# A change to a kernel

A Trainium2 kernel in raw Bass. Each change is traced through the code before it is run; then its result is given, and at the end why.

## The inputs

From the reference program:

~~~python
D_MODEL = 1024
BATCH = 1
SEQ = 512
DEPTH = 1
GRID_W = 64
CTX_LEN = 256
RET_HEADS = 4
RET_DK = 128
RET_DV = 128
RET_CHUNK = 128
WIN_HEADS = 8
WIN_KV_HEADS = 2
WIN_HEAD_DIM = 64
WINDOW = 128
WIN_BLOCK = 128
NA_HEADS = 8
NA_HEAD_DIM = 64
NA_ROWS_MAX = 8
NA_COLS = 16
N_EXPERTS = 16
EXPERT_HIDDEN = 1024
CAPACITY_FACTOR = 2
N_BRANCHES = 3
N_MOD = 6
ROPE_BASE = 10000.0
EPS = 1e-6
NEG_INF = -1e30
RET_QK = RET_HEADS * RET_DK
RET_V = RET_HEADS * RET_DV
WIN_Q = WIN_HEADS * WIN_HEAD_DIM
WIN_KV = WIN_KV_HEADS * WIN_HEAD_DIM
NA_W = NA_HEADS * NA_HEAD_DIM
IN_SPLITS = (('q_r', RET_QK), ('k_r', RET_QK), ('v_r', RET_V), ('g_r', RET_V),
             ('q_w', WIN_Q), ('k_w', WIN_KV), ('v_w', WIN_KV),
             ('q_n', NA_W), ('k_n', NA_W), ('v_n', NA_W),
             ('gates', N_BRANCHES * D_MODEL))
IN_COLS = 2 * RET_QK + 2 * RET_V + WIN_Q + 2 * WIN_KV + 3 * NA_W + N_BRANCHES * D_MODEL
KV_NAMES = ('k_r', 'v_r', 'k_w', 'v_w', 'k_n', 'v_n')
def setup_inputs(seed=0):
    out = dict(first_inputs(seed))
    for name, value in second_inputs(seed + 1).items():
        if name != "x":
            out[name + "_2"] = value
    return out
def setup_inputs(seed=0):
    import zlib
    import numpy as np
    out = dict(_drawn_inputs(seed))
    spreads = {}
    factors = {'b_mod': 2.985,
     'g_mix': 7.649,
     'g_ffn': 7.759,
     'ret_gn': 8.0,
     'win_sink': 8.0,
     'na_rpb': 8.0,
     'mla_q_norm_2': 8.0,
     'mla_kv_norm_2': 6.026,
     'gla_af_b_2': 5.416,
     'gla_ab_b_2': 5.725,
     'pool_scale_2': 4.481,
     'gla_af_w2_2': 3.973,
     'gla_ab_w2_2': 3.941,
     'gla_norm_2': 4.794}
    for name, (base, spread) in spreads.items():
        noise = np.random.default_rng([zlib.crc32(name.encode()), seed]).standard_normal(out[name].shape)
        drawn = base * np.exp(spread * noise) if base else spread * noise
        out[name] = jnp.asarray(drawn.astype(out[name].dtype))
    for name, factor in factors.items():
        out[name] = (out[name] * factor).astype(out[name].dtype)
    return out
~~~

## The kernel

This version passes the check below. Parts that the changes do not touch are left out, as marked.

~~~python
import concourse.bass as bass
from concourse import mybir
from contextlib import ExitStack
import numpy as np
P = 128
D = 1024
KT = D // P
CTX, SEQ = 256, 512
TOK = CTX + SEQ
TT = TOK // P
EPS = 1e-6
NE, CAP, FF = 16, 64, 1024
PAIRS = NE // 2
# ... lines 14 to 25 left out
LAYERS = (0, 1)
# ... lines 27 to 31 left out
def stream_plan():
    def cols(w, lead, name, c0, n):
        return [((name, t), w, lead, None, np.arange(c0 + t * P, c0 + t * P + P)) for t in range(n)]
# ... lines 35 to 40 left out
    def mod2(l, b):
# ... lines 42 to 55 left out
        for b, w, rows in ((0, "w_ret", None), (1, "w_win", win_rows), (2, "w_na", None)):
# ... lines 57 to 126 left out
ARENA = 53184 - 2 * KT * TOK - NSLOT * UNIT - 4096 - NPAR - NCONST - 520
def constants():
# ... lines 129 to 143 left out
    flip = np.zeros((P, P), f)
# ... lines 145 to 172 left out
    for g, w in enumerate((2, 4, 8, 16)):
        for n, off in ((CTX, 0), (SEQ, CTX)):
            tt = np.arange(n)
# ... lines 176 to 184 left out
def program(nc, dram, scratch, out):
# ... lines 186 to 188 left out
    AXX = mybir.AxisListType.X
    plan = [p[0] for p in stream_plan()]
    rounds = padded_tiles(len(plan)) // (NSLOT * 2)
    with ExitStack() as ctx:
        def sbuf(name, cols):
            return ctx.enter_context(nc.sbuf_tensor(name, [P, cols], f32))
        with nc.sbuf_tensor("residual", [P, KT * TOK], f32) as R, nc.sbuf_tensor("hidden", [P, KT * TOK], f32) as H:
            R3, H3 = (a[:, :].rearrange("p (k t) -> p k t", k=KT) for a in (R, H))
        Hhi, Hlo = (ctx.enter_context(nc.sbuf_tensor(n, [P, KT * TOK], f32r))[:, :].rearrange("p (k t) -> p k t", k=KT)
# ... lines 198 to 207 left out
        with nc.sbuf_tensor("arena", [P, ARENA], f32) as arena:
            pass
        arena_parts = ctx.enter_context(nc.sbuf_tensor("arena_parts", [P, ARENA], f32r))
        small = sbuf("small", 520)
        psum = ctx.enter_context(nc.psum_tensor("psum", [P, 8 * 512], f32))
        sems = {}
        def sem(name):
            if name not in sems:
                sems[name] = ctx.enter_context(nc.semaphore(name))
            return sems[name]
        psum_free = [sem(f"psum_free{i}") for i in range(3)]
        loaded = [sem(f"weights_loaded{i}") for i in range(NSLOT)]
        psum_full = sem("psum_full")
        group_no = {}
        def cols(*name):
            g = group_no[name]
            return psum[:, (g % 3) * 1024:(g % 3) * 1024 + 1024]
# ... lines 225 to 230 left out
        def area(at, n):
            assert at + n <= ARENA, (at, n, ARENA)
            return arena[:, at:at + n]
        def split(ap, **kw):
            (k, v), = kw.items()
            return ap.rearrange(f"p ({k} n) -> p {k} n", **kw)
# ... lines 237 to 250 left out
        cond2 = split(small[:, 136:152], a=KT)
# ... lines 252 to 262 left out
        m16 = small[:, 352:356]
        s16 = small[:, 356:360]
        r16 = small[:, 360:364]
        top8 = small[:, 364:372]
        aff = split(small[:, 372:436], a=4)
        posn = split(small[:, 436:500], a=4)
# ... lines 269 to 272 left out
        class Eng:
# ... lines 274 to 276 left out
            def at(self, value, key):
                return value if self.it is None else self.it * self.per.get(key, 0) + value
            def next(self, name, n=1):
                self.seen[name] = self.seen.get(name, 0) + n
                return sem(name), self.at(self.seen[name], name)
            def upto(self, name, total):
                self.seen[name] = max(total, self.seen.get(name, 0))
                return sem(name), self.at(total, name)
            def sig(self, name, n=1):
                self.made[name] = self.made.get(name, 0) + n
                self.last = (sem(name), self.made[name], name)
                return sem(name), n
            def read(self, *name):
                g = group_no[name]
                self.last = (psum_free[g % 3], g // 3 + 1, "slot")
                return psum_free[g % 3], 1
            def own(self):
                s, v, key = self.last
                return s, self.at(v, key)
            def written(self, *name):
                return psum_full, self.at(group_no[name] + 1, "groups")
            def taken(self, *name):
                g = group_no[name]
                return psum_free[g % 3], self.at(g // 3 + 1, "slot")
            def begin(self, it, per):
                self.it, self.per, self.start = it, per, (dict(self.seen), dict(self.made))
            def end(self, turns):
                seen, made = self.start
# ... lines 305 to 356 left out
        def branch_whole(key, b, t):
            return branch_low(key, b, t, arena)
        def branch_high(key, b, t):
            n = TOK if key == ("l", 0) else SEQ
# ... lines 361 to 363 left out
            return arena_parts[:, at:at + n]
# ... lines 365 to 371 left out
        modB = [split(Pm("bmod2" + str(l)), a=24) for l in LAYERS]
        modRow = {("mod1", b): area(D * b if b < 2 else RET + 19200, D) for b in range(6)}
        modRow.update({(("mod2", 0), 0): area(WIN + 10496, D), (("mod2", 0), 1): area(AT2, D),
                       (("mod2", 0), 2): area(RET + 19200, D)})
        modRow.update({(("mod2", 1), b): area(D * b, D) for b in range(3)})
        nSq = split(area(ARENA - 4 * TOK, 3 * TOK), a=3)
        nRs = area(ARENA - TOK, TOK)
        def attn_area(at):
# ... lines 380 to 390 stand in the diff
        eWR = split(area(XP + 20480, 128), a=KT)
        eA = area(XP + 20608, 512)
        eW = split(area(XP + 21120, 1024), a=2)
        eM = area(XP + 22144, 512)
        eC = area(XP + 22656, 512)
# ... lines 396 to 442 left out
        def _(pe):
            E = Eng(pe, "pe")
            state = dict(g=0, tile=0, owed=0, ended=0, token=0)
            def group(*name):
                g = state["g"]
                group_no[name] = g
                state["g"] += 1
                if g >= 3:
                    pe.wait_ge(psum_free[g % 3], E.at(g // 3, "slot"))
                return psum[:, (g % 3) * 1024:(g % 3) * 1024 + 1024]
            def mm(o, lhsT, rhs, start, stop):
                return nc.tensor.matmul(o, lhsT, rhs, start=start, stop=stop)
            def flip(o, a):
                return nc.tensor.transpose(o, a, C("ident")[0:a.shape[0], 0:a.shape[0]])
            def refill(ins):
                if state["owed"]:
                    ins.then_inc(sem("weights_used"), state["owed"])
# ... lines 460 to 485 left out
            def weight_parts(*name):
# ... lines 487 to 489 left out
                pe.wait_ge(sem("tile_split"), i + 1)
                return parts[:, i % 2, 0, :], parts[:, i % 2, 1, :]
            def project_tile(tile, name, chunks, first=False, src=(Hhi, Hlo), ready="hidden_ready"):
                hi, lo = weight_parts(*tile)
                ps = group(*name)
                for k in range(KT):
                    if first:
                        pe.wait_ge(*E.next(ready))
# ... lines 498 to 506 left out
            def project_tokens(tiles, name):
                ps = [group(*name, p) for p in range(TT // 2)]
                for i, tile in enumerate(tiles):
# ... lines 510 to 521 left out
                    if i < len(tiles) - 1:
                        ins.then_inc(sem("token_tile_used"), 1)
                        state["token"] += 1
                        split_reader.append((sem("token_tile_used"), state["token"]))
# ... lines 526 to 528 left out
            def modulation_sums(name, b, c):
                ps = group(name, "row", b)
                for k in range(KT):
                    w = weights((name, b), k)
                    for g in range(4):
                        ins = mm(ps[32 * g:32 * g + 2, 0:256], c[:, k, :], w[:, g * 256:(g + 1) * 256],
                                 k == 0, k == KT - 1)
                        if g == 0:
                            refill(ins)
                    done()
                ins.then_inc(psum_full, 1)
# ... lines 540 to 613 left out
            def branch_product(key, b, g, hi, lo):
                ps = group("branch", key, b, g)
                for t in range(4):
                    y_hi, y_lo = branch_high(key, b, t), branch_low(key, b, t)
                    half = (384,) * 2 if y_hi.shape[1] == TOK else (512,)
# ... lines 619 to 645 left out
            def w_out(key, tiles, chunks):
                for f in range(KT):
                    project_tile(tiles(f), ("out", key, f), chunks, first=f == 0, src=(mHi, mLo),
                                 ready="merged_parts")
# ... lines 650 to 750 left out
            modulation_sums(("mod2", 0), 1, cond2)
# ... lines 752 to 758 left out
            modulation_turn(("mod2", 0), 1)
            def na_score(ps, t, hh, qi):
# ... lines 761 to 763 left out
                return [(ps[:, 0:512], q, k[:, CTX:TOK], True, False),
                        (ps[:, 0:512], C("flip"), nB[:, 2 * t + hh, a0 * 64:(a0 + 8) * 64], False, True),
                        (ps[:, 512:768], q, k[:, 0:CTX], True, True)]
            attention("na", na_score,
                      lambda t, hh, kt: nV[:, kt, (2 * t + hh) * 64:(2 * t + hh) * 64 + 64], attn_area(AT2))
            for n in ("win", "na"):
                pe.wait_ge(*E.taken("O", n, 3))
            pe.wait_ge(*E.next("retention_ready", 4))
# ... lines 772 to 796 stand in the diff
            for tt in range(4):
# ... lines 798 to 819 stand in the diff
                for k in range(KT):
                    for e in range(2):
                        w = weights((kind, j, e), k)
                        before(e, k)
                        for half in range(2):
                            ins = mm(ps[e * 64:e * 64 + 64, half * 512:(half + 1) * 512],
                                     src[:, k, e * 64:(e + 1) * 64], w[:, half * 512:(half + 1) * 512],
                                     k == 0, k == KT - 1)
                            if half == 0:
                                refill(ins)
                        done()
                        if (e, k) == (1, KT - 1):
                            ins.then_inc(psum_full, 1)
                        after(e, k)
# ... lines 834 to 878 stand in the diff
                ins.then_inc(psum_full, 1)
            assert state["owed"] == 1 and state["tile"] % 2 == 0, state
            assert state["ended"] == state["tile"]
# ... lines 882 to 888 stand in the diff
            state["g"] += 6 * (turns - 1)
            state["tile"] += 48 * (turns - 1)
            state["ended"] = state["tile"]
            pair("last", PAIRS - 1, PAIRS - 1, None)
            pe.wait_ge(*E.taken("last", "exp_down"))
            for q in range(4):
# ... lines 895 to 902 stand in the diff
                own = ALL if l == 0 else IMG
                statistics(("pre", l), range(TT))
                for t in range(2):
                    project_tile((("gq", l), t), ("gq", l, t), own, first=t == 0)
                for t in range(2):
# ... lines 908 to 912 left out
                for d in range(2):
                    for t in range(2):
                        ps = group("decay", l, d, t)
                        for ci, (c0, n) in enumerate(ALL):
                            ins = mm(ps[:, ci * 512:ci * 512 + n], w2[32 * d:32 * d + 16, t * P:(t + 1) * P],
# ... lines 918 to 920 left out
                for t in range(2):
                    if l == 0:
                        modulation_sums(("mod2", 1), t, cond2)
                    project_tile((("mq", l), t), ("mq", l, t), own)
                if l == 0:
                    modulation_sums(("mod2", 1), 2, cond2)
# ... lines 927 to 1052 left out
        def _(act):
# ... lines 1054 to 1104 left out
            def shift_in(mod, col, chunks, parted=True):
                for k in range(KT):
# ... lines 1107 to 1115 left out
                    act_(Hhi[:, k, :], H3[:, k, :], ACT.Copy).then_inc(*E.sig("hidden_high"))
            def evac(name, dst, chunks=None, n=None, func=ACT.Copy, rows=(0, P), ahead=False, **kw):
                if ahead:
                    high()
                act.wait_ge(*E.written(*name))
                ps = cols(*name)[rows[0]:rows[1], :]
                src = ps[:, 0:n] if chunks is None else bank_view(ps, chunks)
                act_(dst, src, func, **kw).then_inc(*E.read(*name))
            def attention(name, pw, sink=False, before=None):
# ... lines 1125 to 1127 left out
                def exps(i):
                    t, hh, qi = us[i]
                    L, _ = spans(name, qi)
                    col = (t % 2) * 8 + qi * 2 + hh
                    act.wait_ge(*E.next("negmax_ready"))
                    if sink:
                        h = t + 4 * hh
                        act_(esink[:, col:col + 1], negmax[:, col:col + 1], ACT.Exp,
                             bias=Pm("sink")[:, h:h + 1])
# ... lines 1137 to 1142 left out
                    act_(pP[:, i % 2, 0:L + CTX], ps[:, 512 - L:768], ACT.Exp,
                                bias=negmax[:, col:col + 1], accum_out=sums[:, col:col + 1]).then_inc(*E.read("S", name, i))
                exps(0)
                for i in range(len(us)):
                    if i + 1 < len(us):
                        exps(i + 1)
                    if i % 2:
# ... lines 1150 to 1154 left out
                        act_(pT[:, i % 2, 0:n], ps[:, 0:n], ACT.Copy).then_inc(*E.read("T", name, i))
            def gates(key, chunks):
# ... lines 1157 to 1175 left out
                for k in range(KT):
                    act_(mHi[:, k, v], mMG[:, k, v], ACT.Copy).then_inc(*E.sig("merged_high"))
            act.wait_ge(*E.next("params_loaded", 16))
            act_(cond.rearrange("p a b -> p (a b)"), Pm("cond"), ACT.Silu).then_inc(*E.sig("cond_ready"))
            act_(cond2.rearrange("p a b -> p (a b)"), Pm("cond2"), ACT.Silu).then_inc(*E.sig("cond2_ready"))
            act_(lt1, Pm("decay"), ACT.Abs).then_inc(*E.sig("act_step"))
            act.wait_ge(*E.own())
            act_(lt2, lt1, ACT.Exp, scale=-1.0).then_inc(*E.sig("act_step"))
            act.wait_ge(*E.own())
            act_(lt1, lt2, ACT.Ln, bias=1.0).then_inc(*E.sig("decay_ln"))
# ... lines 1186 to 1200 left out
            for h in range(4):
                act.wait_ge(*E.next("exponent_ready"))
                e = rE if h % 2 == 0 else YC[:, 0:DW]
                act_(e, e, ACT.Exp).then_inc(*E.sig("decay_ready"))
# ... lines 1205 to 1215 left out
            act_(tick[:, 0:1], C("eps"), ACT.Copy).then_inc(*E.sig("act_stage_done"))
# ... lines 1217 to 1226 left out
            act_(tick[:, 0:1], C("eps"), ACT.Copy).then_inc(*E.sig("act_stage_done"))
            for t in range(4):
# ... lines 1229 to 1231 left out
                act_(nQ[0:64, t, :], ps[0:64, 0:SEQ], ACT.Copy, scale=0.125)
                act_(nQb[64:128, t, :], ps[64:128, 0:SEQ], ACT.Copy, scale=0.125).then_inc(*E.read("q_n", t))
            for t in range(4):
                evac(("k_n", t), tok_view(nK[:, t, :], ALL), ALL, ahead=True)
            token_evac(("v_n",), nV)
            modulation_rows(("mod2", 0), 1)
# ... lines 1238 to 1242 left out
            act_(tick[:, 0:1], C("eps"), ACT.Copy).then_inc(*E.sig("act_stage_done"))
# ... lines 1244 to 1250 left out
                act.wait_ge(*E.next("residual_ready"))
                square(R3, k, img)
            root("ffn", pick_tokens(2, 4))
            shift_in(modA, 24, IMG, parted=False)
            act.wait_ge(*E.own())
# ... lines 1256 to 1283 stand in the diff
                own = ALL if l == 0 else IMG
                view = (lambda a: a) if l == 0 else img
                if l == 0:
                    act.wait_ge(*E.next("ctx2_loaded", 16))
                    squares(R3, before=lambda k: act.wait_ge(*E.next("residual_ready")))
# ... lines 1289 to 1294 left out
                shift_in(modB[l], 0, ALL)
                for t in range(2):
                    evac(("gq", l, t), tok_view(gQ[:, t, :], own), own, scale=0.125, ahead=True)
                for t in range(2):
                    evac(("gk", l, t), tok_view(gK[:, t, :], ALL), ALL, ahead=True)
                token_evac(("gv", l), gV)
                evac(("small", l), tok_view(gSM, ALL), ALL, ahead=True)
                for d in range(2):
                    for t in range(2):
                        act.wait_ge(*E.written("decay", l, d, t))
                        ps = cols("decay", l, d, t)
                        bias = Pm(("afb", "abb")[d] + str(l))[:, t:t + 1]
                        act_(tok_view(gT1[:, 2 * d + t, :], ALL), bank_view(ps, ALL), ACT.Abs, bias=bias)\
# ... lines 1308 to 1310 left out
                act_(flat, flat, ACT.Exp, scale=-1.0).then_inc(*E.sig("act_step"))
                act.wait_ge(*E.own())
                act_(flat, flat, ACT.Ln, bias=1.0).then_inc(*E.sig("gla_ln"))
# ... lines 1314 to 1317 left out
                last = gB.rearrange("p a (c n) -> p (a c) n", n=P)[:, :, P - 1:P]
# ... lines 1319 to 1326 left out
                act_(flat, flat, ACT.Exp, scale=1.0 / 16).then_inc(*E.sig("key_decays"))
# ... lines 1328 to 1340 left out
                for c in OWN_CHUNKS[l]:
# ... lines 1342 to 1347 left out
                    act_(y, src, ACT.Copy).then_inc(*E.read("Y", l, c))
# ... lines 1349 to 1358 left out
                act_(tick[:, 0:1], C("eps"), ACT.Copy).then_inc(*E.sig("act_stage_done"))
                act.wait_ge(*E.next("dve_stage_done"))
                act.wait_ge(*E.next("pool_stage_done"))
                act_(mKR[64:96, :], gSM[64:96, :], ACT.Copy).then_inc(*E.sig("rope_key_ready"))
# ... lines 1363 to 1380 left out
                act_(tick[:, 0:1], C("eps"), ACT.Copy).then_inc(*E.sig("act_stage_done"))
# ... lines 1382 to 1390 left out
                for g in range(4):
# ... lines 1392 to 1397 left out
                    if l == 0:
                        act_(pX[:, x0 + 8:x0 + 8 + CTX], ps[:, 0:CTX], ACT.Copy)
                        act_(pX[:, x0 + 280:x0 + 408], ps[:, CTX:384], ACT.Copy)
                        act_(pX[:, x0 + 408:x0 + 792], ps[:, 512:896], ACT.Copy).then_inc(*E.read("px", l, g))
                    else:
                        act_(pX[:, x0 + 280:x0 + 792], ps[:, 0:SEQ], ACT.Copy).then_inc(*E.read("px", l, g))
# ... lines 1404 to 1412 left out
        def _(dve):
            E = Eng(dve, "dve")
            V = nc.vector
            stt, tt_, ts_ = V.scalar_tensor_tensor, V.tensor_tensor, V.tensor_scalar
            def add_square(k, view=lambda a: a):
                dve.wait_ge(*E.next("squares_ready", 1 if k > 1 else 2))
                dve.wait_ge(*E.own())
                tt_(view(nRs), view(nRs), view(nSq[:, (k - 1) % 3, :]), ALU.add).then_inc(*E.sig("squares_added"))
# ... lines 1421 to 1472 left out
            def attention(name, pw, y, col0, sink=False):
# ... lines 1474 to 1476 left out
                def maxes(i):
                    t, hh, qi = us[i]
                    L, _ = spans(name, qi)
# ... lines 1480 to 1530 left out
            def merge(key, chunks):
# ... lines 1532 to 1536 left out
                for f in range(0, KT, 2):
                    for b in range(3):
                        for g in (f, f + 1):
# ... lines 1540 to 1548 left out
                            if b:
                                ins = tt_(o, o, to, ALU.add)
                                if b == 1:
                                    ins.then_inc(*E.sig("dve_step"))
# ... lines 1553 to 1556 left out
                for k in range(KT):
                    dve.wait_ge(*E.next("merged_high"))
                    tt_(mLo[:, k, v], mMG[:, k, v], mHi[:, k, v], ALU.subtract).then_inc(*E.sig("merged_parts"))
            def modulation_add(name, b, mod, bias):
                dve.wait_ge(*E.written(name, "column", b))
                ps = cols(name, "column", b)
                tt_(mod[:, 8 * b:8 * b + 8, :], split(ps[:, 0:16], a=8), split(Pm(bias)[:, 16 * b:16 * b + 16], a=8),
                    ALU.add).then_inc(*E.read(name, "column", b))
                dve.wait_ge(*E.taken(name, "column", b))
            def gained(gm, mod, gain):
                stt(gm, mod[:, 8:16, :], 1.0, split(Pm(gain), a=KT), ALU.add, ALU.mult).then_inc(*E.sig("dve_step"))
# ... lines 1568 to 1572 left out
            ts_(lt2, Pm("decay"), 0.0, None, ALU.min).then_inc(*E.sig("dve_step"))
            dve.wait_ge(*E.own())
            tt_(lg, lt2, lt1, ALU.subtract).then_inc(*E.sig("dve_step"))
            dve.wait_ge(*E.own())
            ts_(lg[:, 4:8], lg[:, 4:8], -1.0, None, ALU.mult).then_inc(*E.sig("dve_step"))
# ... lines 1578 to 1590 left out
            def exponents(h):
# ... lines 1592 to 1595 left out
                ts_(e, rDist, 0.0, lg[:, h:h + 1], ALU.max, ALU.mult).then_inc(*E.sig("dve_step"))
                dve.wait_ge(*E.own())
                tt_(e, e, x2, ALU.add).then_inc(*E.sig("exponent_ready"))
            exponents(0)
            for h in range(4):
# ... lines 1601 to 1608 left out
                ins.then_inc(*E.sig("dve_step"))
                dve.wait_ge(*E.own())
                for pr in range(3):
# ... lines 1612 to 1621 left out
                    ins.then_inc(*E.read("rS", h, pr))
                if h:
                    modulation_add("mod1", 1 + h, modA, "bmod")
            for h in range(4):
                dve.wait_ge(*E.written("rmean", h))
                ps = cols("rmean", h)
                stt(A3[:, h, :], ps[:, 0:512], -1.0 / P, A3[:, h, :], ALU.mult, ALU.add).then_inc(*E.read("rmean", h))
            modulation_add("mod1", 5, modA, "bmod")
            stt(gmF.rearrange("p (a b) -> p a b", b=1), modA[:, 32:40, 0:1], 1.0,
                       Pm("gffn").rearrange("p (a b) -> p a b", b=1), ALU.add, ALU.mult).then_inc(*E.sig("dve_step"))
# ... lines 1632 to 1635 left out
            ts_(by_head(var), by_head(ps[:, 0:4 * TT]), 1.0 / P, EPS, ALU.mult, ALU.add)\
                .then_inc(*E.read("stat", "ret"))
            dve.wait_ge(*E.next("std_ready"))
            V.reciprocal(by_head(rstd), by_head(rstd)).then_inc(*E.sig("rstd_ready"))
            for h in range(4):
                dve.wait_ge(*E.written("rstd", ("ret", h)))
                ps = cols("rstd", ("ret", h))
                stt(A3[:, h, :], A3[:, h, :], Pm("retgn")[:, h:h + 1], ps[:, 0:SEQ], ALU.mult, ALU.mult)\
                    .then_inc(*E.read("rstd", ("ret", h)))
                dve.wait_ge(*E.taken("rstd", ("ret", h)))
                dve.wait_ge(*E.taken("g_r", h))
                tt_(A3[:, h, :], A3[:, h, :], rSG[:, h, :], ALU.mult).then_inc(*E.sig("retention_ready"))
# ... lines 1648 to 1655 left out
            dve.wait_ge(sem("rotated"), E.made["rotated"])
            V.tensor_copy(wKb[64:128, :], wK[64:128, :]).then_inc(*E.sig("dve_step"))
# ... lines 1658 to 1665 left out
            modulation_add(("mod2", 0), 1, modB[0], "bmod20")
# ... lines 1667 to 1674 left out
            for f in range(KT):
                dve.wait_ge(*E.written("out", 0, f))
                ps = cols("out", 0, f)
                stt(R3[:, f, CTX:TOK], ps[:, 0:SEQ], modA[:, 16 + f, 0:1], R3[:, f, CTX:TOK],
                           ALU.mult, ALU.add).then_inc(*E.read("out", 0, f))
# ... lines 1680 to 1682 left out
                    add_square(f - 1, img)
            add_square(KT - 1, img)
            inverse_std("ffn", 2, 4, D)
            scale_in("ffn", lambda k, c: gmF[:, k:k + 1])
            dve.wait_ge(*E.own())
# ... lines 1688 to 1709 stand in the diff
                V.max(top8[0:NE, :], a).then_inc(*E.sig("dve_step"))
                dve.wait_ge(*E.own())
                V.match_replace(b, top8[0:NE, :], a, -1.0).then_inc(*E.sig("dve_step"))
                dve.wait_ge(*E.own())
            ts_(eM[0:NE, :], eW[0:NE, (CAP // 8) % 2, :], 0.0, None, ALU.is_lt).then_inc(*E.sig("dve_step"))
            dve.wait_ge(*E.own())
            V.memset(eA[0:NE, :], 1.0).then_inc(*E.sig("dve_step"))
            dve.wait_ge(*E.own())
            V.tensor_tensor_scan(eC[0:NE, :], eA[0:NE, :], eM[0:NE, :], 0.0, ALU.mult, ALU.add).then_inc(*E.sig("dve_step"))
            dve.wait_ge(*E.own())
# ... lines 1720 to 1737 stand in the diff
                                     ps[:, 0:1024]).then_inc(*E.read("PG", q))
            def tokens(*name):
# ... lines 1740 to 1748 stand in the diff
                dve.wait_ge(*E.own())
                V.tensor_copy(tick[:, 6:7], ps[:, 0:1]).then_inc(*E.read(*n))
            def pair(tag, following):
                for f in range(KT):
                    dve.wait_ge(*E.next("combine_product"))
                    stt(R3[:, f, CTX:TOK], psum[:, (6 + f % 2) * 512:(7 + f % 2) * 512], modA[:, 40 + f, 0:1],
                        R3[:, f, CTX:TOK], ALU.mult, ALU.add).then_inc(*E.sig("combined"))
                dve.wait_ge(*E.taken(tag, "exp_gate"))
                dve.wait_ge(*E.written(tag, "exp_up"))
                ps = cols(tag, "exp_up")
# ... lines 1759 to 1772 stand in the diff
            dve.wait_ge(*E.upto("combined", E.made["combined"]))
            for q in range(4):
                dve.wait_ge(*E.written("comb", q))
                ps = cols("comb", q)
                for i in range(2):
                    f = 2 * q + i
                    ins = stt(R3[:, f, CTX:TOK], ps[:, i * 512:(i + 1) * 512], modA[:, 40 + f, 0:1],
# ... lines 1780 to 1782 left out
                    else:
                        ins.then_inc(*E.read("comb", q))
# ... lines 1785 to 1791 left out
            inverse_std("final", 2, 4, D)
            dve.wait_ge(*E.written("rstd", "final"))
            ps = cols("rstd", "final")
            for k in range(KT):
                stt(R3[:, k, CTX:TOK], R3[:, k, CTX:TOK], Pm("gfinal")[:, k:k + 1], ps[:, CTX:TOK],
                    ALU.mult, ALU.mult).then_inc(*E.sig("residual_ready"))
            spread_done("final")
            for l in LAYERS:
                own = ALL if l == 0 else IMG
                view = (lambda a: a) if l == 0 else (lambda a: a[:, CTX:TOK])
                L = str(l)
                gained(gmB, modB[l], "pre" + L)
                tt_(pgB, modB[l][:, 16:24, :], split(Pm("post" + L), a=KT), ALU.mult).then_inc(*E.sig("dve_step"))
# ... lines 1805 to 1813 left out
                for d in range(2):
                    for t in range(2):
# ... lines 1816 to 1818 left out
                        bias = Pm(("afb", "abb")[d] + L)[:, t:t + 1]
                        ts_(tok_view(gLM[:, 2 * d + t, :], ALL), bank_view(ps, ALL), bias, 0.0,
                                   ALU.add, ALU.min).then_inc(*E.read("decay", l, d, t))
# ... lines 1822 to 1824 left out
                tt_(flat(gLM), flat(gLM), flat(gT1), ALU.subtract).then_inc(*E.sig("dve_step"))
# ... lines 1826 to 1837 left out
                tt_(gTc[:, 12:24, :], end(12, 24, P - 1), gBc[:, 12:24, :], ALU.subtract).then_inc(*E.sig("dve_step"))
                dve.wait_ge(*E.own())
                tt_(flat(gB[:, 2:4, :]), flat(gT1[:, 2:4, :]), flat(gLM[:, 2:4, :]), ALU.add).then_inc(*E.sig("dve_step"))
# ... lines 1841 to 1846 left out
                for d in range(2):
                    a = flat(gT1[:, 2 * d:2 * d + 2, :])
                    tt_(a, a, flat(gK), ALU.mult).then_inc(*E.sig("decayed_keys"))
# ... lines 1850 to 1852 left out
                for d, order in enumerate(SCAN):
                    for n, c in enumerate(order[:-1]):
# ... lines 1855 to 1864 left out
                        ins.then_inc(*E.read("U", l, d, c))
                        dve.wait_ge(*E.taken("U", l, d, c))
                def chunk_exponents(c):
# ... lines 1868 to 1878 left out
                    ins.then_inc(*E.sig("dve_step"))
# ... lines 1880 to 1883 left out
                def chunk_products(c):
# ... lines 1885 to 1887 left out
                    for d in range(2):
                        x = QI[:, 2 * d:2 * d + 2, :]
                        tt_(x, x, gQ[:, :, c * P:(c + 1) * P], ALU.mult)
                        for b in range(2):
                            rows = slice(64 * b, 64 * b + 64)
# ... lines 1893 to 1899 left out
                for i in range(2):
                    V.memset(gChunk(i)[3].rearrange("p a s b n -> p (a s b n)"), 0.0).then_inc(*E.sig("dve_step"))
# ... lines 1902 to 1946 left out
                V.tensor_copy(v, ps[:, q0:q0 + qn]).then_inc(*E.sig("dve_step"))
# ... lines 1948 to 2072 left out
            pool.dma_start(eWR, dram["router"]).then_inc(sem("router_loaded"), 16)
# ... lines 2074 to 2160 left out
    for i, (name, w, lead, rows, cols) in enumerate(plan):
# ... lines 2162 to 2222 left out
~~~

## The check

Each version is built for the chip and then run in the instruction-level simulator with its race detector on. The run must end, and the outputs must be finite and agree with the reference within bounds. A version can fail by a data race, a semaphore race, a deadlock, NaN or inf, wrong values, a read of memory that it has not written, or a refusal by the build. The simulator fills memory that was never written with NaN and refuses most reads of bytes that still belong to an earlier tile.

## Change 1, to the kernel above

~~~diff
--- before.py
+++ after.py
@@ -380,11 +380,14 @@
             return (split(area(at, 2 * TOK), a=2), split(area(at + 2 * TOK, 2 * TOK), a=2),
                     split(area(at + 4 * TOK, 1024), a=2))
         XP = 0
-        eP = H3[:, :, :].rearrange("p k t -> p (k t)")[:, 0:4096].rearrange("p (t n) -> p t n", t=4)
-        eHT = split(area(XP, 4096), a=4)
-        ePG = split(area(XP + 4096, 4096), a=PAIRS)
-        eYE = area(XP + 8192, D)
-        ePg = split(area(XP + 16384, 4096), a=4)
+        eHot = Hlo[:, :, :].rearrange("p k t -> p (k t)")[:, 0:4096].rearrange("p (t n) -> p t n", t=4)
+        eHi, eLo = (split(arena_parts[:, at:at + 4096], a=4) for at in (XP, XP + 10240))
+        ePG = split(arena_parts[:, XP + 4096:XP + 8192], a=PAIRS)
+        eYhi, eYlo = arena_parts[:, XP + 8192:XP + 9216], arena_parts[:, XP + 9216:XP + 10240]
+        eXT = area(XP + 14336, 1024)
+        eGate, eGateNext = area(XP + 15360, 1), area(XP + 15361, 1)
+        eSel = split(arena_parts[:, XP + 15872:XP + 16384], a=4)
+        eP, eSelf = eHot.bitcast(f32), eSel.bitcast(f32)
         eXE = split(area(XP + 16384, 1024), a=KT)
         eSG, eHID = area(XP + 17408, 1024), area(XP + 18432, 1024)
         eHF = split(area(XP + 19456, 1024), a=KT)
@@ -772,25 +775,30 @@
             merge(0, IMG, [split(Y, a=4) for Y in (YA, YB, YC)], (), src0=CTX)
             w_out(0, lambda f: ("w_out", f), IMG)
             statistics("ffn", range(2, TT))
-            pe.wait_ge(*E.next("ffn_hidden_ready", KT))
-            for tt in range(4):
+            pe.wait_ge(*E.next("router_loaded", 16))
+            ps = [group("router", n) for n in range(2)]
+            for k in range(KT):
+                pe.wait_ge(*E.next("ffn_hidden_ready"))
+                for tt in range(4):
+                    at = (tt % 2) * 512
+                    ins = mm(ps[tt // 2][:, at:at + NE], H3[:, k, CTX + tt * P:CTX + (tt + 1) * P], eWR[:, k, :],
+                             k == 0, k == KT - 1)
+                    if k == KT - 1 and tt % 2:
+                        ins.then_inc(psum_full, 1)
+            def hidden_turn(tt):
                 ps = group("HT", tt)
                 for k in range(KT):
                     ins = flip(ps[:, k * P:(k + 1) * P], H3[:, k, CTX + tt * P:CTX + (tt + 1) * P])
                 ins.then_inc(psum_full, 1)
-            pe.wait_ge(*E.next("router_loaded", 16))
-            ps = group("router")
-            for tt in range(4):
-                for k in range(KT):
-                    ins = mm(ps[:, tt * NE:(tt + 1) * NE], H3[:, k, CTX + tt * P:CTX + (tt + 1) * P], eWR[:, k, :],
-                             k == 0, k == KT - 1)
-            ins.then_inc(psum_full, 1)
-            modulation_sums(("mod2", 0), 2, cond2)
+            for tt in range(3):
+                hidden_turn(tt)
             pe.wait_ge(*E.next("router_softmax"))
             ps = group("affT")
             for tt in range(4):
                 ins = flip(ps[0:NE, tt * P:(tt + 1) * P], aff[:, tt, :])
             ins.then_inc(psum_full, 1)
+            hidden_turn(3)
+            modulation_sums(("mod2", 0), 2, cond2)
             modulation_turn(("mod2", 0), 2, free=False)
             pe.wait_ge(*E.next("slots_ready"))
             ps = group("pos")
@@ -798,22 +806,34 @@
                 ins = nc.tensor.transpose(ps[:, tt * NE:(tt + 1) * NE], eC[0:NE, tt * P:(tt + 1) * P],
                                           C("ident")[0:NE, 0:NE])
             ins.then_inc(psum_full, 1)
-            pe.wait_ge(*E.next("assigned", 4))
-            for q in range(4):
+            def slot_turn(q):
                 ps = group("PG", q)
                 for i in range(2):
                     for tt in range(4):
                         j = 2 * q + i
-                        ins = flip(ps[:, i * 512 + tt * P:i * 512 + (tt + 1) * P], ePg[:, tt, j * P:(j + 1) * P])
+                        ins = flip(ps[:, i * 512 + tt * P:i * 512 + (tt + 1) * P], eP[:, tt, j * P:(j + 1) * P])
                 ins.then_inc(psum_full, 1)
-            for q in range(4):
-                pe.wait_ge(*E.taken("PG", q))
-                pe.wait_ge(*E.taken("HT", q))
-            def gather(ps, j, k):
+            def gather(tag, chosen, ready=lambda tt: None):
+                ps = group(tag, "XE")
                 for tt in range(4):
-                    ins = mm(ps[:, k * P:(k + 1) * P], eHT[:, tt, k * P:(k + 1) * P],
-                             eP[:, tt, bass.ds(j * P, P)], tt == 0, tt == 3)
-                return ins
+                    ready(tt)
+                    for half in range(2):
+                        for n, part in enumerate((eHi, eLo)):
+                            ins = mm(ps[:, half * 512:(half + 1) * 512], chosen[:, tt, 0:P],
+                                     part[:, tt, half * 512:(half + 1) * 512], tt == 0 and n == 0,
+                                     tt == 3 and n == 1)
+                ins.then_inc(psum_full, 1)
+            def slot_gates(chosen, j):
+                for tt in range(4):
+                    ins = mm(psum[:, 6 * 512:6 * 512 + 2], chosen[:, tt, 0:P], aff[:, tt, bass.ds(j * 2, 2)],
+                             tt == 0, tt == 3)
+                ins.then_inc(sem("pair_gates"), 1)
+            def gathered_turn(tag):
+                pe.wait_ge(*E.taken(tag, "XE"))
+                ps = group(tag, "XT")
+                for k in range(KT):
+                    ins = flip(ps[:, k * P:(k + 1) * P], eXT[:, k * P:(k + 1) * P])
+                ins.then_inc(psum_full, 1)
             def expert_product(tag, kind, j, src, before=lambda e, k: None,
                                after=lambda e, k: None):
                 ps = group(tag, kind)
@@ -834,45 +854,54 @@
             def pair(tag, named, j, following):
                 g = state["g"] - 1
                 def combine_step(e, k):
-                    if e:
-                        f = k
-                        if f == 0:
-                            pe.wait_ge(psum_free[g % 3], E.at(g // 3 + 1, "slot"))
-                        pe.wait_ge(*E.next("combined"))
-                        mm(psum[:, (6 + f % 2) * 512:(7 + f % 2) * 512], eYE[:, f * P:(f + 1) * P],
-                           arena[:, bass.ds(j * SEQ + (XP + 4096 - SEQ), SEQ)], True, True)\
-                            .then_inc(sem("combine_product"), 1)
+                    if e and k:
+                        for f in range(k - 1, k if k < KT - 1 else KT):
+                            if f == 0:
+                                pe.wait_ge(psum_free[g % 3], E.at(g // 3 + 1, "slot"))
+                            pe.wait_ge(*E.next("combined"))
+                            for n, y in enumerate((eYhi, eYlo)):
+                                ins = mm(psum[:, (6 + f % 2) * 512:(7 + f % 2) * 512], y[:, f * P:(f + 1) * P],
+                                         arena_parts[:, bass.ds(j * SEQ + (XP + 4096 - SEQ), SEQ)], n == 0, n == 1)
+                            ins.then_inc(sem("combine_product"), 1)
                 expert_product(tag, "exp_gate", named, eXE, after=combine_step)
-                def gather_step(e, k):
-                    if following is not None and e:
-                        f = k
-                        if f == 0:
-                            group(tag, "XE")
-                        ins = gather(cols(tag, "XE"), following, f)
-                        if f == KT - 1:
-                            ins.then_inc(psum_full, 1)
-                expert_product(tag, "exp_up", named, eXE, after=gather_step)
-                for half in range(2):
-                    if half == 0:
-                        pe.wait_ge(*E.next("expert_hidden"))
-                    else:
+                expert_product(tag, "exp_up", named, eXE)
+                if following is not None:
+                    pe.wait_ge(*E.next("selected"))
+                    gather(tag, eSel)
+                pe.wait_ge(*E.next("expert_hidden"))
+                ps = group(tag, "HF")
+                for f in range(KT):
+                    if f == 4:
                         pe.wait_ge(*E.taken(tag, "exp_up"))
-                    ps = group(tag, "HF", half)
-                    for i in range(4):
-                        f = 4 * half + i
-                        ins = flip(ps[:, i * P:(i + 1) * P], eHID[:, f * P:(f + 1) * P])
-                    ins.then_inc(psum_full, 1)
+                    ins = flip(ps[:, f * P:(f + 1) * P], eHID[:, f * P:(f + 1) * P])
+                    if f == 3:
+                        ins.then_inc(sem("hidden_turned"), 1)
+                ins.then_inc(psum_full, 1)
                 def transposed(e, k):
-                    if e == 0 and k % 4 == 0:
-                        pe.wait_ge(*E.taken(tag, "HF", k // 4))
+                    if (e, k) == (0, 0):
+                        pe.wait_ge(*E.next("hidden_first"))
+                    if (e, k) == (0, 4):
+                        pe.wait_ge(*E.taken(tag, "HF"))
+                if following is not None:
+                    gathered_turn(tag)
+                    pe.wait_ge(sem("combined"), E.at(E.seen["combined"] + 1, "combined"))
+                    slot_gates(eSelf, following)
                 expert_product(tag, "exp_down", named, eHF, transposed)
                 if following is not None:
-                    pe.wait_ge(*E.taken(tag, "XE"))
-            ps = group("XE", "first")
-            for k in range(KT):
-                ins = gather(ps, 0, k)
-            ins.then_inc(psum_full, 1)
-            pe.wait_ge(*E.taken("XE", "first"))
+                    pe.wait_ge(*E.taken(tag, "XT"))
+            def first_ready(tt):
+                pe.wait_ge(*E.next("assigned"))
+                pe.wait_ge(*E.taken("HT", tt))
+            gather("first", eHot, first_ready)
+            slot_gates(eP, 0)
+            slot_turn(0)
+            slot_turn(1)
+            gathered_turn("first")
+            slot_turn(2)
+            slot_turn(3)
+            for q in range(4):
+                pe.wait_ge(*E.taken("PG", q))
+            pe.wait_ge(*E.taken("first", "XT"))
             while state["g"] % 3:
                 ps = group("pad", state["g"])
                 ins = mm(ps[:, 0:2], C("ident"), C("ident")[:, 0:2], True, True)
@@ -882,7 +911,7 @@
             turns = PAIRS - 1
             with pe.Fori(0, turns) as it:
                 E.begin(it, {"groups": 6, "slot": 2, "ring": 16 * 24 // NSLOT, "expert_hidden": 1,
-                             "combined": 8})
+                             "combined": 8, "hidden_first": 1, "selected": 1})
                 pair("loop", 0, it, it + 1)
                 assert state["owed"] == 1
                 E.end(turns)
@@ -895,8 +924,9 @@
                 ps = group("comb", q)
                 for i in range(2):
                     f = 2 * q + i
-                    ins = mm(ps[:, i * 512:(i + 1) * 512], eYE[:, f * P:(f + 1) * P], ePG[:, PAIRS - 1, :],
-                             True, True)
+                    for n, y in enumerate((eYhi, eYlo)):
+                        ins = mm(ps[:, i * 512:(i + 1) * 512], y[:, f * P:(f + 1) * P], ePG[:, PAIRS - 1, :],
+                                 n == 0, n == 1)
                 ins.then_inc(psum_full, 1)
             statistics("final", range(2, TT))
             for l in LAYERS:
@@ -1256,28 +1286,46 @@
             act_(tick[:, 0:1], C("eps"), ACT.Copy).then_inc(*E.sig("act_stage_done"))
             act.wait_ge(*E.next("dve_stage_done"))
             act.wait_ge(*E.next("pool_stage_done"))
-            for tt in (0, 2):
-                evac(("HT", tt), eHT[:, tt, :], n=1024)
-            act.wait_ge(*E.next("router_max"))
-            act.wait_ge(*E.written("router"))
-            ps = cols("router")
+            act.wait_ge(*E.next("router_max", 2))
+            for n in range(2):
+                act.wait_ge(*E.written("router", n))
+                ps = cols("router", n)
+                for i in range(2):
+                    tt = 2 * n + i
+                    ins = act_(aff[:, tt, :], ps[:, i * 512:i * 512 + NE], ACT.Exp, bias=m16[:, tt:tt + 1],
+                               accum_out=s16[:, tt:tt + 1])
+                ins.then_inc(*E.read("router", n))
             for tt in range(4):
-                ins = act_(aff[:, tt, :], ps[:, tt * NE:(tt + 1) * NE], ACT.Exp, bias=m16[:, tt:tt + 1],
-                           accum_out=s16[:, tt:tt + 1])
-            ins.then_inc(*E.read("router"))
+                act.wait_ge(*E.written("HT", tt))
+                act_(eHi[:, tt, :], cols("HT", tt), ACT.Copy).then_inc(*E.sig("turned_high"))
             modulation_rows(("mod2", 0), 2)
             high_again()
+            evac(("first", "XE"), eXT, n=1024)
+            def take_gates():
+                act.wait_ge(*E.next("pair_gates"))
+                for e in range(2):
+                    rows = slice(64 * e, 64 * e + 64)
+                    ins = act_(eGateNext[rows, :], psum[rows, 6 * 512 + e:6 * 512 + e + 1], ACT.Copy)
+                ins.then_inc(*E.sig("gates_ready"))
+            take_gates()
             for q in (0, 2):
                 evac(("PG", q), ePG[:, 2 * q:2 * q + 2, :].rearrange("p a n -> p (a n)"), n=1024)
-            def pair(tag):
+            def pair(tag, following):
+                if following is not None:
+                    act_(eSel, eHot[:, :, bass.ds(following * P, P)], ACT.Copy).then_inc(*E.sig("selected"))
                 evac((tag, "exp_gate"), eSG, n=1024, func=ACT.Silu)
-                evac((tag, "HF", 0), eHF[:, 0:4, :].rearrange("p a n -> p (a n)"), n=512)
-                evac((tag, "exp_down"), eYE, n=1024)
+                if following is not None:
+                    evac((tag, "XE"), eXT, n=1024)
+                    evac((tag, "XT"), eXE.rearrange("p a n -> p (a n)"), n=1024)
+                    take_gates()
+                act.wait_ge(*E.next("gate_set"))
+                act.wait_ge(*E.written(tag, "exp_down"))
+                act_(eYhi, cols(tag, "exp_down"), ACT.Copy, scale=eGate).then_inc(*E.sig("expert_high"))
             with act.Fori(0, PAIRS - 1) as it:
-                E.begin(it, {"groups": 6, "slot": 2})
-                pair("loop")
+                E.begin(it, {"groups": 6, "slot": 2, "pair_gates": 1, "gate_set": 1})
+                pair("loop", it + 1)
                 E.end(PAIRS - 1)
-            pair("last")
+            pair("last", None)
             squares(R3, img, before=lambda k: act.wait_ge(*E.next("residual_ready")))
             root("final", pick_tokens(2, 4))
             for l in LAYERS:
@@ -1688,22 +1736,26 @@
             V.memset(tick[:, 1:2], 0.0).then_inc(*E.sig("dve_stage_done"))
             dve.wait_ge(*E.next("act_stage_done"))
             dve.wait_ge(*E.next("pool_stage_done"))
-            for tt in (1, 3):
-                dve.wait_ge(*E.written("HT", tt))
-                ps = cols("HT", tt)
-                V.tensor_copy(eHT[:, tt, :], ps[:, 0:1024]).then_inc(*E.read("HT", tt))
-            dve.wait_ge(*E.written("router"))
-            ps = cols("router")
-            V.reduce_max(m16, split(ps[:, 0:4 * NE], a=4), AXX, negate=True).then_inc(*E.sig("router_max"))
-            dve.wait_ge(*E.taken("router"))
+            def turned_low(tt):
+                dve.wait_ge(*E.next("turned_high"))
+                tt_(eLo[:, tt, :], cols("HT", tt), eHi[:, tt, :], ALU.subtract).then_inc(*E.read("HT", tt))
+            for n in range(2):
+                dve.wait_ge(*E.written("router", n))
+                ps = cols("router", n)
+                V.reduce_max(m16[:, 2 * n:2 * n + 2], split(ps, a=2)[:, :, 0:NE], AXX, negate=True)\
+                    .then_inc(*E.sig("router_max"))
+            dve.wait_ge(*E.taken("router", 0))
+            dve.wait_ge(*E.taken("router", 1))
             V.reciprocal(r16, s16).then_inc(*E.sig("dve_step"))
             dve.wait_ge(*E.own())
             tt_(aff, aff, r16.unsqueeze(2).to_broadcast([P, 4, NE]), ALU.mult)\
                 .then_inc(*E.sig("router_softmax"))
+            for tt in range(3):
+                turned_low(tt)
             dve.wait_ge(*E.written("affT"))
             ps = cols("affT")
             V.tensor_copy(eW[0:NE, 0, :], ps[0:NE, 0:512]).then_inc(*E.read("affT"))
-            modulation_add(("mod2", 0), 2, modB[0], "bmod20")
+            turned_low(3)
             dve.wait_ge(*E.taken("affT"))
             for n in range(CAP // 8):
                 a, b = eW[0:NE, n % 2, :], eW[0:NE, (n + 1) % 2, :]
@@ -1720,18 +1772,16 @@
             tt_(eC[0:NE, :], eC[0:NE, :], eM[0:NE, :], ALU.mult).then_inc(*E.sig("dve_step"))
             dve.wait_ge(*E.own())
             V.tensor_scalar_add(eC[0:NE, :], eC[0:NE, :], -1.0).then_inc(*E.sig("slots_ready"))
+            modulation_add(("mod2", 0), 2, modB[0], "bmod20")
             dve.wait_ge(*E.written("pos"))
             ps = cols("pos")
             V.tensor_copy(posn, split(ps[:, 0:4 * NE], a=4)).then_inc(*E.read("pos"))
             dve.wait_ge(*E.taken("pos"))
             slots = C("slots").unsqueeze(1).to_broadcast([P, NE, CAP])
             for tt in range(4):
-                p3 = split(eP[:, tt, :], a=NE)
-                tt_(p3, slots, posn[:, tt, :].unsqueeze(2).to_broadcast([P, NE, CAP]), ALU.is_equal).then_inc(*E.sig("dve_step"))
-                dve.wait_ge(*E.own())
-                tt_(split(ePg[:, tt, :], a=NE), p3, aff[:, tt, :].unsqueeze(2).to_broadcast([P, NE, CAP]),
-                    ALU.mult).then_inc(*E.sig("assigned"))
-            for q in (1, 3):
+                tt_(split(eHot[:, tt, :], a=NE), slots, posn[:, tt, :].unsqueeze(2).to_broadcast([P, NE, CAP]),
+                    ALU.is_equal).then_inc(*E.sig("assigned"))
+            def slots_turned(q):
                 dve.wait_ge(*E.written("PG", q))
                 ps = cols("PG", q)
                 V.tensor_copy(ePG[:, 2 * q:2 * q + 2, :].rearrange("p a n -> p (a n)"),
@@ -1740,9 +1790,15 @@
                 dve.wait_ge(*E.written(*name))
                 ps = cols(*name)
                 V.tensor_copy(eXE.rearrange("p a n -> p (a n)"), ps).then_inc(*E.read(*name))
-            tokens("XE", "first")
-            for i in range(2):
-                V.memset(eYE[:, i * 512:(i + 1) * 512], 0.0).then_inc(*E.sig("combined"))
+            def set_gates():
+                dve.wait_ge(*E.next("gates_ready"))
+                V.tensor_copy(eGate, eGateNext).then_inc(*E.sig("gate_set"))
+            set_gates()
+            slots_turned(1)
+            tokens("first", "XT")
+            slots_turned(3)
+            for y in (eYhi, eYlo):
+                V.memset(y.bitcast(f32), 0.0).then_inc(*E.sig("combined"))
             for n in [k for k in group_no if k[0] == "pad"]:
                 dve.wait_ge(*E.written(*n))
                 ps = cols(*n)
@@ -1759,14 +1815,22 @@
                 tt_(eHID[:, 0:512], eSG[:, 0:512], ps[:, 0:512], ALU.mult).then_inc(*E.sig("expert_hidden"))
                 tt_(eHID[:, 512:1024], eSG[:, 512:1024], ps[:, 512:1024], ALU.mult)\
                     .then_inc(*E.read(tag, "exp_up"))
+                dve.wait_ge(*E.next("hidden_turned"))
+                ps = cols(tag, "HF")
+                V.tensor_copy(eHF[:, 0:4, :].rearrange("p a n -> p (a n)"), ps[:, 0:512])\
+                    .then_inc(*E.sig("hidden_first"))
+                dve.wait_ge(*E.written(tag, "HF"))
+                V.tensor_copy(eHF[:, 4:8, :].rearrange("p a n -> p (a n)"), ps[:, 512:1024])\
+                    .then_inc(*E.read(tag, "HF"))
+                dve.wait_ge(*E.next("expert_high"))
+                stt(eYlo, cols(tag, "exp_down"), eGate, eYhi, ALU.mult, ALU.subtract)\
+                    .then_inc(*E.read(tag, "exp_down"))
                 if following:
-                    tokens(tag, "XE")
-                dve.wait_ge(*E.written(tag, "HF", 1))
-                ps = cols(tag, "HF", 1)
-                V.tensor_copy(eHF[:, 4:8, :].rearrange("p a n -> p (a n)"), ps[:, 0:512])\
-                    .then_inc(*E.read(tag, "HF", 1))
+                    dve.wait_ge(*E.taken(tag, "exp_down"))
+                    set_gates()
             with dve.Fori(0, PAIRS - 1) as it:
-                E.begin(it, {"groups": 6, "slot": 2, "combine_product": 8})
+                E.begin(it, {"groups": 6, "slot": 2, "combine_product": 8, "hidden_turned": 1, "gates_ready": 1,
+                             "expert_high": 1})
                 pair("loop", True)
                 E.end(PAIRS - 1)
             pair("last", False)
~~~

### Trace

1. Hunks in order.
 - Layout: `eHot` is `Hlo` flat 0:4096. `eHi` is at XP, `ePG` at 4096, `eYhi`/`eYlo` at 8192/9216, `eLo` at 10240, `eXT` at 14336, the gates at 15360/15361, `eSel` at 15872.
 - PE routing: two router groups, `HT` through `hidden_turn`, affT, then the mod2 row.
 - PE gather: one-hot stationary, hi/lo moving, then the `XT` transpose. `slot_gates` writes bank 6.
 - PE pair: combine shifted by one k and done in two parts, one `HF` group, `XE` and `XT`.
 - Loop tables, and the final combine in two parts.
 - ACT: `turned_high`, `take_gates`, `selected`, `eYhi`.
 - DVE: `turned_low`, unscaled `assigned`, `set_gates`, memsets of both y parts, `hidden_first`, `eYlo`.

2. Layout. The ranges are 0-4096, 4096-8192, 8192-10240, 10240-14336, 14336-15360, 15360-15362 and 15872-16384, followed by the unchanged `eXE` at 16384. None overlap, and all lie below the highest existing `eC`. `eHot` may share bytes with `H3`, since only two big tensors are subtracted in `ARENA`. DVE writes `eHot` after `E.written("pos")`, and `pos` follows `hidden_turn(3)` and the router on PE. MATMULs complete in program order, so the reads of `H3` are finished.

3. Router. At k=0, four matmuls open one accumulation each. `at = (tt % 2) * 512` in two groups gives four separate banks, so no start flag clears another's bits. The increments come at k=7 for tt=1 and tt=3, matching groups 0 and 1. The DVE maxima read columns 0:NE of each bank. ACT waits for two `router_max`, then releases both.

4. Do the slots deadlock before the loop? The order is router0, router1, HT0, HT1, HT2, affT, HT3, row, column, pos, XE, PG0, PG1, XT, PG2, PG3. affT needs HT0 free, which `turned_low(0)` does after the softmax. HT3 needs HT1, and row needs HT2. Column needs affT, freed by the copy into `eW`. pos needs HT3. XE needs row (ACT). PG0 needs column, whose `modulation_add` follows `slots_ready` and does not depend on PG0. PG1 needs pos, XT needs XE, PG2 needs PG0, PG3 needs PG1. No cycle appears.

5. The moved `modulation_add` lets `eA`, `eM` and `eC` be written before the mod2 row is read. That row sits at RET + 19200, and RET is in a left-out line. Whether they overlap cannot be settled here. All the new buffers lie below 19200.

6. Gather values. Output rows are slots and columns are D; `gathered_turn` turns each 128-block into [d, slot], as `eXE` expects. `slot_gates` yields [slot, 2]. `take_gates` takes column 0 for rows 0-63 and column 1 for 64-127, the two experts of the pair. Scaling moves from `ePG` to y, which is the same product. The PSUM operands are legal for ACT and DVE, the partition starts are 0 and 64, and the f32r operands pair with f32r.

7. Bank 6. In pair it, the products f=0..7 wait for combined 8it+1..8it+8. DVE's release of f=6 raises the count to 8it+2+7 = 8it+9. `slot_gates` waits for `E.seen["combined"] + 1` = 8it+9, so the reader of bank 6 is done; f=7 uses bank 7. The next f=0 waits for the prior exp_down release, made after `expert_high`, which ACT signals after `take_gates`. The first trip is covered by `set_gates` preceding the memsets on DVE.

8. Loop slots, starting at g%3=0: gate 0, up 1, XE 2, HF 0, XT 1, down 2, six groups and two per slot. HF needs gate free (ACT `eSG`). XT needs up free, and the f==4 wait covers that. Down needs XE free. ACT's order of eSel, gate, XE, XT, gates, down matches PE. DVE's order of combined, up, HF halves, down, set_gates also matches. The last pair has gate, up, HF, down, and the waits on `selected`, `XE`, `XT` and the new gates are dropped on all sides.

9. Counts. `pair_gates`, `gates_ready` and `gate_set` are each 1+7, with eight `gate_set` waits on ACT. `hidden_first`, `hidden_turned` and `expert_high` are one per pair. The per tables carry each name that is waited for.

10. Reuse. `eSel` is overwritten after ACT waited for the previous `pair_gates`, which follows the gather. `eGateNext` is rewritten after PE waited for 8it+9, hence after DVE's previous copy. `eGate` changes only after exp_down is taken. `eXT` is rewritten after the previous XT was written. `eYhi` is written after exp_down is written, later than the combine's reads, and `eYlo` after that. DVE reads HF columns 0:512 while PE writes the second bank, so no shared bank arises.

11. First combine. Are both y parts zeroed before f=0? `for y in (eYhi, eYlo): V.memset(...)` gives combined 1 after `eYhi` and 2 after `eYlo`. PE's f=0 waits only for 1 but reads both parts. The old code zeroed column halves, so 1 sufficed. The only other wait is `psum_free[g % 3]` of the group before the loop. If that group is a pad, DVE releases it after both memsets, which orders `eYlo`. If no pad is needed, it is PG3, released by `slots_turned(3)` before the memsets, and f=0 races with the second memset.

12. Are there pads? With N earlier groups, this version has N+16 and the old one N+14. Pads exist unless (N+16)%3 is 0, that is, N%3 is 2. N depends on left-out PE lines for retention and attention, so it cannot be formed. One residue of three exposes the race.

13. The first trip's moving operand at XP+3584 is the tail of `eHi`, written and finite, times zero. The final comb uses `ePG[:, 7]` after exp_down is taken. Both hold.

14. Weighing: all printed chains close except the `eYlo` memset, which rests on pads being present, and the row overlap of step 5, unseen. The riskiest new access is PE's f=0 read of `eYlo`, closed by the pad release when a pad exists. The forecast leans to a pass, with a data race at that read as the leading alternative.

Verdict before the run: it passes the check (chance of passing: 60 in 100).

### Result

The version passed the check. It also gave the right result on a Trainium2 chip.

## Why change 1 passed

A near version read memory that it had not written, or went out of bounds:

~~~text
RuntimeError: Attempt to read data for sbuf tensor hidden (id: 7) accessed memory that's potentially conflicting with
  - hidden_low (line 197, 
~~~

From that version to this one (the hunks that bear on the fault; 5 others are left out):

~~~diff
--- before.py
+++ after.py
@@ -381,5 +381,4 @@
                     split(area(at + 4 * TOK, 1024), a=2))
         XP = 0
-        eP = H3[:, :, :].rearrange("p k t -> p (k t)")[:, 0:4096].rearrange("p (t n) -> p t n", t=4)
         eHot = Hlo[:, :, :].rearrange("p k t -> p (k t)")[:, 0:4096].rearrange("p (t n) -> p t n", t=4)
         eHi, eLo = (split(arena_parts[:, at:at + 4096], a=4) for at in (XP, XP + 10240))
@@ -389,5 +388,5 @@
         eGate, eGateNext = area(XP + 15360, 1), area(XP + 15361, 1)
         eSel = split(arena_parts[:, XP + 15872:XP + 16384], a=4)
-        eSelf = split(area(XP + 15872, 512), a=4)
+        eP, eSelf = eHot.bitcast(f32), eSel.bitcast(f32)
         eXE = split(area(XP + 16384, 1024), a=KT)
         eSG, eHID = area(XP + 17408, 1024), area(XP + 18432, 1024)
~~~

The easiest place to break is the fp32 view of the one-hot assignment. DVE writes it through `eHot`, a view of `Hlo` (0/1 from `ALU.is_equal`). PE then reads it as fp32 in `slot_turn` and `slot_gates(eP, 0)`.

The near version took `eP` from `H3`, so those reads named tensor `hidden` while the bytes had been written as `hidden_low`. Its message names exactly these two: a read of `hidden` conflicting with `hidden_low`. The read instruction is not named; likely it is the first `slot_gates(eP, 0)`.

The passing line is `eP, eSelf = eHot.bitcast(f32), eSel.bitcast(f32)`: same bytes, same tensor as the writer. `eSelf` had the same flaw over the `arena` / `arena_parts` pair. ACT writes `eSel` through `arena_parts`, while the near version read it through `area(...)`. Its run stopped earlier, so that second refusal is not run.

The rule comes from the stated check and the message: most reads must go through the tensor that owns the bytes, or the simulator refuses them. Chip behaviour of the near version is not run; the passing version was right on the chip.

The trace in hindsight. The forecast was right, but no step tested the point that the near version broke. Step 2 noted that `eHot` "may share bytes with `H3`" and closed only the write order; it never asked under which tensor name `eP` and `eSelf` are read. Steps 7 to 10 carry the forecast, and their counts recount correctly: `combined` 8it+9, six groups per pair, two per slot. Step 12's N+16 groups before the pads, against N+14 in the old code, recount correctly too.

Steps 5 and 12 rest on left-out lines. The pass shows no conflict from the moved row addition, and no race on the `eYlo` memset. Step 11's hazard is therefore not met in this version; likely a pad group exists, whose release follows both memsets. The pad count itself stays unprinted.

To carry over. When a change gives one buffer a second dtype view and two tensors share its bytes, check that every read goes through the same tensor as the latest write, for instance by a bitcast of the written view.
